# A change to a kernel

A Trainium2 kernel in raw Bass. Each change is traced through the code before it is run; then its result is given, and at the end why.

## The inputs

From the reference program:

~~~python
D_MODEL = 2048
BATCH = 1
SEQ = 256
DEPTH = 2
HEAD_DIM = 64
A_Q_HEADS = D_MODEL // (2 * HEAD_DIM)
A_KV_HEADS = 2
A_WINDOW = 128
B_HEADS = D_MODEL // (2 * HEAD_DIM)
C_HEADS = D_MODEL // HEAD_DIM
C_PAIRS = ((128, 1), (512, 4), (2048, 16))
BLOCK = 128
D_FF = ((8 * D_MODEL // 3 + 255) // 256) * 256
N_EVEN = (DEPTH + 1) // 2
N_ODD = DEPTH // 2
EVEN_IN = (A_Q_HEADS + 2 * A_KV_HEADS + 3 * B_HEADS) * HEAD_DIM
EVEN_OUT = (A_Q_HEADS + B_HEADS) * HEAD_DIM
ODD_IN = 3 * C_HEADS * HEAD_DIM
ODD_OUT = C_HEADS * HEAD_DIM
RMS_EPS = 1e-6
kernel_name = 'hybrid_swa_sink_stickbreak_dilated'
_drawn_inputs = setup_inputs
def setup_inputs(seed: int = 0) -> dict:
    key = jax.random.key(seed)
    ks = jax.random.split(key, 15)
    def normal(k, shape, scale):
        return jax.random.normal(k, shape, jnp.float32) * scale
    out_scale = (2.0 * DEPTH) ** -0.5
    return {
        'x': normal(ks[0], (BATCH, SEQ, D_MODEL), 1.0),
        'attn_norm': 1.0 + normal(ks[1], (DEPTH, D_MODEL), 0.1),
        'ffn_norm': 1.0 + normal(ks[2], (DEPTH, D_MODEL), 0.1),
        'even_w_in': normal(ks[3], (N_EVEN, D_MODEL, EVEN_IN), D_MODEL ** -0.5),
        'even_q_norm': 1.0 + normal(ks[4], (N_EVEN, HEAD_DIM), 0.1),
        'even_k_norm': 1.0 + normal(ks[5], (N_EVEN, HEAD_DIM), 0.1),
        'even_sinks': normal(ks[6], (N_EVEN, A_Q_HEADS), 0.5),
        'even_w_out': normal(ks[7], (N_EVEN, EVEN_OUT, D_MODEL), EVEN_OUT ** -0.5 * out_scale),
        'odd_w_in': normal(ks[8], (N_ODD, D_MODEL, ODD_IN), D_MODEL ** -0.5),
        'odd_q_norm': 1.0 + normal(ks[9], (N_ODD, HEAD_DIM), 0.1),
        'odd_k_norm': 1.0 + normal(ks[10], (N_ODD, HEAD_DIM), 0.1),
        'odd_w_out': normal(ks[11], (N_ODD, ODD_OUT, D_MODEL), ODD_OUT ** -0.5 * out_scale),
        'ffn_w_gate': normal(ks[12], (DEPTH, D_MODEL, D_FF), D_MODEL ** -0.5),
        'ffn_w_up': normal(ks[13], (DEPTH, D_MODEL, D_FF), D_MODEL ** -0.5),
        'ffn_w_down': normal(ks[14], (DEPTH, D_FF, D_MODEL), D_FF ** -0.5 * out_scale),
    }
def setup_inputs(seed=0):
    import zlib
    import numpy as np
    out = dict(_drawn_inputs(seed))
    spreads = {}
    factors = {'even_q_norm': 6.21,
     'even_k_norm': 5.646,
     'even_sinks': 23.683,
     'odd_q_norm': 4.162,
     'odd_k_norm': 4.096}
    for name, (base, spread) in spreads.items():
        noise = np.random.default_rng([zlib.crc32(name.encode()), seed]).standard_normal(out[name].shape)
        drawn = base * np.exp(spread * noise) if base else spread * noise
        out[name] = __import__('jax').numpy.asarray(drawn.astype(out[name].dtype))
    for name, factor in factors.items():
        out[name] = (out[name] * factor).astype(out[name].dtype)
    return out
~~~

## The kernel

This version passes the check below. Parts that the changes do not touch are left out, as marked.

~~~python
from contextlib import ExitStack, contextmanager
import numpy as np
import concourse.bass as bass
from concourse import mybir
F32 = mybir.dt.float32
F32R = mybir.dt.float32r
U16 = mybir.dt.uint16
ALU = mybir.AluOpType
ACT = mybir.ActivationFunctionType
AX_X = mybir.AxisListType.X
P = 128
HD = 64
GROUP = 8
NB = 512
CHUNK = 4 * NB
HALF = CHUNK // 2
RAW = 4
SPLIT = 4
AHEAD = 3
EPS = 1e-6
NEG = -1e30
S384 = 3 * P
BODY = ("seven", "eight", "eight", "seven", "eight", "eight", "eight", "eight")
PARTS = {"seven": ("two", "one", "sums_a", "sums_b"), "eight": ("pair", "pair")}
KINDS = tuple(kind for of in BODY for kind in PARTS[of])
FIRST_K = 4
SEVENS = tuple((FIRST_K + i) % len(BODY) for i, of in enumerate(BODY) if of == "seven")
def ends_of_use(body):
    at, out = 0, []
    for of in body:
# ... lines 31 to 38 left out
class Count:
    def __init__(self):
        self.c, self.per, self.i = 0, 0, None
    def past(self, n):
        return self.i is not None or self.c >= n
    def value(self, more=0, unit=1):
        at = (self.c + more) * unit
        return at if self.i is None else self.i * (self.per * unit) + at
    def slot(self, ring, more=0):
        assert self.per % ring == 0
        return (self.c + more) % ring
    def turn(self, ring, more=0, plus=0, unit=1):
        at = ((self.c + more) // ring + plus) * unit
        return at if self.i is None else self.i * (self.per // ring * unit) + at
class Counts:
    def __init__(self):
        self.half = Count()
        self.chunk = Count()
        self.made = Count()
        self.raw = Count()
# ... lines 59 to 64 stand in the diff
        self.xT = Count()
        self.rms = Count()
        self.norm = Count()
        self.qkT = Count()
        self.turn = Count()
        self.on_pe = Count()
        self.x_turn = Count()
        self.pair = Count()
        self.hT = Count()
        self.kt = Count()
        self.sets = [Count(), Count()]
# ... lines 76 to 82 stand in the diff
        with eng.Fori(0, rounds) as i:
            for v, k in every:
                v.i, v.per = (i, k) if k else (None, 0)
            yield i
            for (v, k), c in zip(every, start):
                assert v.c in (c, c + k), (v.c, c, k)
                v.i, v.c, v.per = None, c + rounds * k, 0
def steps_at(slots, k):
    at, pairs, lag = slots
# ... lines 92 to 115 left out
    for j, (at, merge) in enumerate(CHAINS_A):
# ... lines 117 to 119 left out
    at = 4 * g
# ... lines 121 to 131 left out
def make_constants(n_a, n_c):
# ... lines 133 to 149 left out
    bias = np.stack([np.float32(2.0 ** (-8.0 * (h + 1) / n)) * -np.maximum(dist, 0.0) + mask for h, n, mask in masked])
    bias = bias.reshape(len(masked) // 2, 2, P, S384).transpose(0, 2, 1, 3)
    return np.concatenate([v.astype(np.float32) for v in parts.values()], 1), \
        {n: v.shape[1] for n, v in parts.items()}, bias.astype(np.float32)
def decoder_kernel(nc, widths, x_in, attn_norm, ffn_norm, even_w_in, even_q_norm, even_k_norm, even_sinks,
# ... lines 155 to 157 left out
    FF = w_gate.shape[2]
    MT = SEQ // P
    KT = D // P
    JB = D // NB
    XQ = 3
    FB = FF // NB
# ... lines 164 to 169 left out
    OFF, at = {}, 0
# ... lines 171 to 178 left out
    with ExitStack() as ctx:
        def sb(name, shape, dt, stack=ctx):
            return stack.enter_context(nc.sbuf_tensor(name, shape, dt))
        def sem(name):
            return ctx.enter_context(nc.semaphore(name))
        sb("to_2k", [P, 480], F32)
        raw = sb("raw", [P, RAW, CHUNK], F32)
        w_hi = sb("w_hi", [P, SPLIT, HALF], F32R)
        w_lo = sb("w_lo", [P, SPLIT, HALF], F32R)
        xT_hi = sb("xT_hi", [P, KT, SEQ], F32R)
# ... lines 189 to 195 stand in the diff
            hT = sb("hT", [P, FK, SEQ], F32, s1)
            silu_g = sb("silu_g", [P, MT, NB], F32, s1)
            hid = sb("hid", [P, MT, NB], F32, s1)
            words = sb("words", [P, 2, MT, NB], U16, s1)
# ... lines 200 to 208 stand in the diff
        k_nat = sb("k_nat", [P, MT, NB], F32)
        v_nat = sb("v_nat", [P, MT, NB], F32)
        qT = sb("qT", [P, 4, SEQ], F32)
        kT = sb("kT", [P, 4, SEQ], F32)
# ... lines 213 to 215 left out
        s_buf = sb("s_buf", [P, 2, S384], F32)
        p_buf = sb("p_buf", [P, 2, S384], F32)
        t_buf = sb("t_buf", [P, 2, S384], F32)
        with ExitStack() as s3:
            p_words = sb("p_words", [P, 2, 2, 2, S384], U16, s3)
# ... lines 221 to 229 stand in the diff
        x_wordsT = (n_wordsT[:, :, :, :, :], q_wordsT)
        c = {n: sb(n, [P, w], F32) for n, w in widths.items()}
        ident = c["ident"]
        gains = sb("gains", [P, 2 * 2 * KT], F32)
# ... lines 234 to 248 left out
        work = [work_all[:, i, :] for i in range(4)]
        down_bank = [acc[0:2], acc[2:4], work[0:2], work[2:4]]
        one_g, six, five = acc[0], acc[2], acc[3]
# ... lines 252 to 257 stand in the diff
        first_loaded = sem("first_loaded")
        third_loaded = sem("third_loaded")
        zeros_made = sem("zeros_made")
# ... lines 261 to 266 left out
        lo_ready = sem("lo_ready")
# ... lines 268 to 274 left out
        xT_ready = sem("xT_ready")
# ... lines 276 to 336 left out
        def for_cut(t):
            return t[:, :].unsqueeze(1).unsqueeze(1).broadcast_to([P, 2, 2, P])
        def load_x(eng, j):
            eng.dma_start(x[:, :, j * NB:(j + 1) * NB],
                          x_in[0].rearrange("(m p) n -> p m n", p=P)[:, :, j * NB:(j + 1) * NB]
                          ).then_inc(x_loaded[j], 16)
        def taken_out(eng, n):
# ... lines 344 to 358 stand in the diff
            raw_halves = {"plain": 1, "pair": 1, "one": 2}.get(kind, 0)
# ... lines 360 to 365 stand in the diff
            n = Counts()
            e.n = n
            norm_a = e.norm_a
# ... lines 369 to 378 left out
            def norm_b(t):
                e.norm_b(t)
                n.norm.c += 1
            def qkT(src, dst, gain, gone=0):
# ... lines 383 to 390 left out
            def nat_words(src, plain=False):
# ... lines 392 to 416 left out
            def block(acc_set, src=(xT_hi, xT_lo), extra=None, first=False, added=None, then="plain"):
                x0 = n.xT.c // JB * JB if n.xT.c % JB else n.xT.c - JB
                for k in range(8):
                    half(hi=then if k + AHEAD >= 8 else "plain", lo=then if k + AHEAD - 1 >= 8 else "plain",
                         src=src, kts=(2 * k, 2 * k + 1), acc_set=acc_set, start=k == 0, stop=k == 7,
# ... lines 422 to 430 left out
            def rms(step):
# ... lines 432 to 451 left out
            def out_projection(gain, kind):
                src = (oT_hi, oT_lo)
# ... lines 454 to 488 left out
            def feed_forward(layer):
# ... lines 490 to 515 left out
                        e.hidden_turn()
                    if k == 7:
                        e.hidden(j)
                        n.hT.c += 1
# ... lines 520 to 527 stand in the diff
                    kinds = 2 * len(ks) * ("pair",) + ahead
                    for i in range(2 * len(ks)):
                        kt = 2 * ks[0] + i
                        half(hi=kinds[i + AHEAD], lo=kinds[i + AHEAD - 1], kt=kt, start=kt == 0, held=held and kt == 0,
                             first_sets=kt == 2 and not held, stop=stop and kt == KT - 1, direct_stop=not stop and kt == 2 * SEVENS[-1] - 1)
                        extra(i)
                def seven(f):
                    kinds = PARTS["seven"] + AHEAD * ("pair",)
                    for i in range(len(PARTS["seven"])):
                        last = f == len(SEVENS) - 1
                        if last and i == 2:
                            e.direct_out(1)
# ... lines 540 to 552 stand in the diff
                            e.hidden_turn()
                    def tail(i):
                        if i == 0:
# ... lines 556 to 562 stand in the diff
                    seven(1)
# ... lines 564 to 571 stand in the diff
                def last_chunk(i):
                    if i == 1:
                        e.hidden_words()
                    if i == 2:
# ... lines 576 to 586 left out
                def rows(at, tiles=4, start=False):
# ... lines 588 to 703 left out
        class Steps:
            def __init__(self, begin=nothing, first_tiles=nothing, second_high=nothing, second_turn=nothing, keep_busy=nothing, first_split=nothing, half=nothing, evacuate=nothing,
                         evacuate_kv=nothing, xT=nothing, norm_a=nothing, norm_b=nothing, qkT=nothing,
                         attend=nothing, partial=nothing, residual=nothing, down_residual=nothing,
                         squares=nothing, rms=nothing, gate=nothing, up=nothing, hidden_words=nothing,
                         hidden_turn=nothing, hidden=nothing, stage=nothing, nat_words=nothing,
                         nat_merge=nothing, nat_scale=nothing, key_merge=nothing,
                         x_words=nothing, x_merge=nothing, x_take=nothing,
                         x_forms=nothing, sums=nothing, direct_out=nothing, mix=nothing):
                self.n, self.begin, self.keep_busy, self.first_split = None, begin, keep_busy, first_split
                self.first_tiles, self.second_high, self.second_turn = first_tiles, second_high, second_turn
                self.half, self.evacuate, self.evacuate_kv, self.xT = half, evacuate, evacuate_kv, xT
                self.norm_a, self.norm_b, self.qkT, self.attend = norm_a, norm_b, qkT, attend
                self.partial, self.residual, self.down_residual = partial, residual, down_residual
                self.squares, self.rms = squares, rms
                self.gate, self.up, self.hidden, self.stage = gate, up, hidden, stage
                self.hidden_words, self.hidden_turn = hidden_words, hidden_turn
                self.nat_words, self.nat_merge, self.nat_scale = nat_words, nat_merge, nat_scale
                self.key_merge, self.x_words, self.x_merge, self.x_take = key_merge, x_words, x_merge, x_take
                self.x_forms, self.sums, self.direct_out, self.mix = x_forms, sums, direct_out, mix
        block = ctx.enter_context(nc.Block())
        @block.sync
        def _(sp):
            n = Counts()
            def chunk(src, tiles=None):
                if n.chunk.past(RAW):
                    sp.wait_ge(lo_ready, n.half.value(2 * (1 - RAW)))
                s = n.chunk.slot(RAW)
                dst = raw[:, s, :]
                if tiles:
                    dst = dst.rearrange("p (t n) -> p t n", t=tiles)
                sp.dma_start(dst, src).then_inc(raw_loaded[s], 16)
                n.chunk.c += 1
                n.half.c += 2
            def pair_chunk(layer, k, cols, halves, freed):
                sp.wait_ge(lo_ready, n.half.value(-freed))
# ... lines 740 to 748 stand in the diff
            def columns(w, cols, which=range(KT // 4), after=None):
                wv = w.rearrange("(c t p) n -> c p t n", t=4, p=P)
                for k in which:
                    chunk(wv[k][:, :, cols], 4)
                    if after and k in after:
                        after[k]()
            turned, turned_nat, turned_x = Count(), Count(), Count()
            def turn_nat():
                turned_nat.c += 1
                sp.wait_ge(n_split, turned_nat.c)
                if turned_nat.c > 1:
                    sp.wait_ge(n_merged, 2 * (turned_nat.c - 1))
                if turned_x.c:
                    sp.wait_ge(x_merged, 2 * turned_x.c)
                sp.dma_start_transpose(n_wordsT[:, :, :, :, :].rearrange("p w m t q -> p (w m t) q"),
                                       n_words.rearrange("p w m n -> p (w m n)")).then_inc(n_turned, 16)
            def turn_x(j):
                turned_x.c += 1
                sp.wait_ge(x_split, turned_x.c)
                if j < 2:
                    sp.wait_ge(n_merged, 2 * turned_nat.c)
                if turned_x.c > 2:
                    sp.wait_ge(x_merged, 2 * (turned_x.c - 2))
# ... lines 772 to 775 left out
            def turn_weights():
                turned.c += 1
                b = (turned.c - 1) % 2
                sp.wait_ge(p_split, turned.c)
                if turned.c > 2:
                    sp.wait_ge(pt_merged, 2 * (turned.c - 2))
# ... lines 782 to 786 left out
            def load_bias(s):
                if s >= 2:
                    sp.wait_ge(max_made, s - 1)
                sp.dma_start(bias[:, s % 2, :, :], bias_in[s]).then_inc(bias_loaded[s % 2], 16)
            def after(turns, chunks):
                return {k: turns[c] for k, c in chunks if c in turns}
            def out_projection(w, turns={}):
                for which in (range(3), [3]):
                    for j in range(JB):
                        first = 3 * j if len(which) == 3 else 12 + j
                        columns(w, slice(j * NB, (j + 1) * NB), which,
                                after(turns, [(k, first + i) for i, k in enumerate(which)]))
            def feed_forward(layer):
                columns(w_gate[layer], slice(0, NB), after={1: lambda: turn_x(0), 2: lambda: turn_x(1), 3: lambda: turn_x(2)})
                columns(w_up[layer], slice(0, NB))
                ends, whole = ends_of_use(BODY)
                begins = [at - 2 for at in ends]
                for k in range(FIRST_K):
                    pair_chunk(layer, k, slice(NB, 2 * NB), 2, 2 * (RAW - 1))
                with n.loop(sp, FB - 2, chunk=8, up=8, half=whole) as j:
                    for i, of in enumerate(BODY):
                        k = (FIRST_K + i) % len(BODY)
                        freed = begins[i] - ends[i - RAW] + (whole if i < RAW else 0)
                        pair_chunk(layer, k, bass.ds(j * NB + (NB if k >= FIRST_K else 2 * NB), NB), len(PARTS[of]), freed)
                for k in range(FIRST_K, KT // 2):
                    pair_chunk(layer, k, slice((FB - 1) * NB, FB * NB), 2, 2 * (RAW - 1))
                with n.loop(sp, FK // 4 - 1, chunk=4, half=8) as j:
                    for t in range(4):
                        chunk(w_down[layer][bass.ds(j * (4 * P) + t * P, P), :])
                for t in (FK - 4, FK - 3):
                    chunk(w_down[layer][t * P:(t + 1) * P, :])
                rest = w_down[layer][(FK - 2) * P:, :].rearrange("(t p) n -> p t n", p=P)
                for b in range(2):
                    chunk(rest[:, :, b * HALF:(b + 1) * HALF], 2)
            load_x(sp, 0)
            sp.dma_start(ident[:, :], consts[:, OFF["ident"]:OFF["ident"] + P]).then_inc(gain_loaded, 16)
            first = even_w_in[0].rearrange("(c t p) n -> c p t n", t=2, p=P)
            def half_load(h, loaded):
                sp.dma_start(raw[:, h // 2, (h % 2) * HALF:(h % 2 + 1) * HALF].rearrange("p (t n) -> p t n", t=2),
                             first[h][:, :, 0:NB]).then_inc(loaded, 16)
# ... lines 827 to 841 left out
            for name in BIG:
                sp.dma_start(c[name][:, :], consts[:, OFF[name]:OFF[name] + widths[name]]).then_inc(big_loaded, 16)
# ... lines 844 to 860 left out
            for j in range(JB):
                for m in range(MT):
                    sp.wait_ge(result_ready, j * MT + m + 1)
                    sp.dma_start(out[0, m * P:(m + 1) * P, j * NB:(j + 1) * NB],
                                 x[:, m, j * NB:(j + 1) * NB]).then_inc(stored, 16)
            sp.wait_ge(stored, 16 * JB * MT)
        @block.gpsimd
        def _(pool):
            def begin():
# ... lines 870 to 877 left out
                pool.dma_start(sinks[:, :], even_sinks[0:1, :].broadcast_to([P, NA])).then_inc(const_loaded, 16)
                pool.wait_ge(const_loaded, 16 * CONSTS)
            def rms():
                pool.wait_ge(msq_ready, e.n.rms.value(1))
                pool.tensor_tensor(rstd[:, :], msq[:, :], c["half"][:, 0:MT], ALU.pow).then_inc(rstd_ready, 1)
            def norm_b(t):
                pool.wait_ge(hsum_ready, e.n.norm.value(1))
                w = GROUP if t is k_dup else MT * GROUP
                pool.tensor_tensor(hrstd[:, 0:w], hsum[:, 0:w], c["half"][:, 0:w], ALU.pow).then_inc(hrstd_ready, 1)
            def nat_words(src, plain):
# ... lines 888 to 892 left out
                else:
                    pool.wait_ge(normed, n.norm.value())
                if n.turn.c:
                    pool.wait_ge(n_turned, 16 * n.turn.c)
                if n.x_turn.c:
                    pool.wait_ge(x_merged, 2 * n.x_turn.c)
                pairs = src[:, :, :].rearrange("p m n -> p (m n)").bitcast(U16).rearrange("p (n w) -> p n w", w=2)
# ... lines 900 to 906 stand in the diff
            def split(kind="plain"):
                n = e.n
                if n.made.i is None and n.made.c >= HALVES:
                    return
                s, r = n.made.slot(SPLIT), n.raw.slot(2 * RAW)
                if n.made.i is None and n.made.c in (0, 2):
                    act.wait_ge(third_loaded if n.made.c else first_loaded, 16)
                elif kind in ("plain", "pair", "two"):
                    act.wait_ge(raw_loaded[r // 2], n.raw.turn(2 * RAW, plus=1, unit=16))
# ... lines 916 to 925 stand in the diff
                for r, g in ((0, attn_norm), (2 * KT, ffn_norm)):
                    act.dma_start(s_buf[r:r + 2 * KT, 0, 0:P],
                                  g.rearrange("l (t p) -> (l t) p", p=P)).then_inc(gain_loaded, 16)
# ... lines 929 to 932 left out
            def evacuate(dst, acc_set, pairs):
                n = e.n
                act.wait_ge(half_used, n.half.value())
                act.wait_ge(rstd_ready, n.rms.value())
                if dst is v_nat:
                    act.wait_ge(o_done, n.pair.value(pairs))
                elif n.turn.c:
                    act.wait_ge(n_split, n.turn.c)
                    if n.x_turn.c:
                        act.wait_ge(x_merged, 2 * n.x_turn.c)
                elif n.qkT.past(1):
                    act.wait_ge(qkT_done, n.qkT.value())
# ... lines 945 to 947 left out
            def nat_merge(dst, w, turn, scored):
                if w == 0:
                    act.wait_ge(n_turned, 16 * turn)
# ... lines 951 to 956 left out
            def x_merge(j, turn):
                n, b = e.n, (turn - 1) % 2
                act.wait_ge(x_turned[b], 16 * ((turn + 1) // 2))
# ... lines 960 to 967 left out
            def x_take(gain, j, turn):
                b = (turn - 1) % 2
                act.wait_ge(x_merged, 2 * turn)
# ... lines 971 to 976 left out
            def nat_scale(by, turn):
                act.wait_ge(n_merged, 2 * turn)
# ... lines 979 to 1006 left out
            def squares(j, ready):
# ... lines 1008 to 1012 left out
                if n.rms.c or j:
                    act.wait_ge(sumsq_ready, n.rms.c * JB + j)
# ... lines 1015 to 1019 left out
            def qkT(src, dst, gain, gone):
                act.wait_ge(qkT_done, e.n.qkT.value(1))
# ... lines 1022 to 1031 left out
            def attend(what, j, gone, kind, kt0, slope, kv, scored=None):
# ... lines 1033 to 1036 left out
                if what == "hi":
# ... lines 1038 to 1040 left out
                    dst = oT_hi[:, bass.ds(kt0 + j, 1), :].rearrange("p a (m q) -> p (a m) q", m=MT)
                    act.activation(dst, out_banks(j), ACT.Copy).then_inc(ohi_ready, 1)
# ... lines 1043 to 1060 left out
                if what == "score":
# ... lines 1062 to 1064 left out
                    for b in range(2):
                        for m, (lo, hi) in enumerate(((0, P), (P, S384))):
                            last = act.activation(p_buf[:, b, lo:hi], s_buf[:, b, lo:hi], ACT.Exp,
                                                  bias=nmax[:, b, m:m + 1], accum_out=den[:, b, m:m + 1])
# ... lines 1069 to 1072 left out
                if (what, kind) == ("qk", "stick"):
# ... lines 1074 to 1080 left out
                    act.activation(s_buf[:, :, :], s_buf[:, :, :], ACT.Ln, bias=1.0).then_inc(log_ready, 1)
            def gate(acc_set, banks):
                n = e.n
                act.wait_ge(half_used, n.half.value())
                act.wait_ge(rstd_ready, n.rms.value())
                if n.sets[1].past(1):
                    act.wait_ge(acc_free[1], n.sets[1].value())
# ... lines 1088 to 1090 left out
            def x_forms(k):
                if k == 4:
                    act.wait_ge(form_made, 3 * e.n.ffn.value())
                    act.activation(form_hi[:, :, :, :], forms, ACT.Copy).then_inc(fhi_ready, 1)
            def direct_out(i):
                n = e.n
                if i == 0:
                    act.wait_ge(words_ready, n.hT.value(1))
                    act.wait_ge(acc_free[1], n.sets[1].value())
# ... lines 1100 to 1107 left out
            def mix(i):
                n = e.n
                if i == 0:
                    act.wait_ge(wordsT_loaded, n.hT.value(unit=16))
                    act.wait_ge(half_used, n.half.value(-1))
                    act.activation(shared[:, 0, :], one_g, ACT.Copy).then_inc(one_out, 1)
                if i in (2, 4):
                    m = i // 2 - 1
                    act.wait_ge(mixed, n.mix.value(unit=MT) + m + 1)
# ... lines 1117 to 1139 left out
        def _(dve):
            def split(kind="plain"):
                n = e.n
                if n.made.i is None and n.made.c >= HALVES:
# ... lines 1144 to 1167 stand in the diff
                if k == 0:
                    dve.wait_ge(xT_ready, n.xT.value())
                    for f, of in enumerate(SEVENS):
                        last = dve.tensor_tensor(xs_sum[:, f, :, :], xT_hi[:, 2 * of:2 * of + 2, :].bitcast(F32),
                                                 xT_lo[:, 2 * of:2 * of + 2, :].bitcast(F32), ALU.add)
# ... lines 1173 to 1178 left out
                if k == 2:
                    dve.wait_ge(form_made, 3 * done - 2)
                    dve.tensor_tensor(forms[:, :, 3, :], forms[:, :, 2, :], xs_sum[:, :, 1, P:SEQ], ALU.add).then_inc(form_made, 1)
                    dve.wait_ge(form_made, 3 * done - 1)
                    dve.tensor_tensor(forms[:, :, 0, :], xs_sum[:, :, 1, 0:P], forms[:, :, 3, :], ALU.subtract).then_inc(form_made, 1)
                if k == 5:
                    dve.wait_ge(fhi_ready, done)
                    dve.tensor_tensor(form_lo[:, :, :, :], forms, form_hi[:, :, :, :].bitcast(F32), ALU.subtract).then_inc(flo_ready, 1)
            def mix(i):
                n = e.n
                made, t = n.mix.value(unit=2), n.mix.value(unit=MT)
                if i == 1:
                    dve.wait_ge(half_used, n.half.value(-i - 1))
                    dve.wait_ge(direct_free, n.direct.value(unit=4))
                    dve.wait_ge(one_out, n.mix.value(1))
                    dve.tensor_tensor(shared[:, 0, :], shared[:, 0, :], six, ALU.subtract).then_inc(mix_made, 1)
                    dve.tensor_tensor(silu_g[:, 0, :], one_g, silu_g[:, 0, :], ALU.add).then_inc(mixed, 1)
                if i == 2:
                    dve.wait_ge(mix_made, made + 1)
                    dve.tensor_tensor(shared[:, 1, :], shared[:, 0, :], five, ALU.add).then_inc(mix_made, 1)
                if i == 3:
                    dve.wait_ge(mix_made, made + 2)
                    dve.tensor_tensor(silu_g[:, 1, :], shared[:, 1, :], silu_g[:, 1, :], ALU.add).then_inc(mixed, 1)
                if i == 5:
                    dve.tensor_tensor(hid[:, :, :], acc_all[:, 1:2, :].broadcast_to([P, MT, NB]), hid[:, :, :],
                                      ALU.add).then_inc(acc_free[1], 1)
                if i == 6:
                    dve.wait_ge(acc_free[1], n.sets[1].value(1))
                    dve.tensor_tensor(hid[:, :, :], hid[:, :, :], shared, ALU.subtract).then_inc(mix_two, 1)
                if i == 7:
                    dve.wait_ge(mix_two, n.mix.value(1))
# ... lines 1210 to 1215 left out
            def begin():
# ... lines 1217 to 1225 left out
            def nat_words(src, plain):
# ... lines 1227 to 1229 left out
                dve.wait_ge(normed, n.norm.value())
                if n.turn.c:
                    dve.wait_ge(n_turned, 16 * n.turn.c)
# ... lines 1233 to 1243 left out
            def key_merge(dst, w, turn, scored):
                if w == 0:
                    dve.wait_ge(n_turned, 16 * turn)
# ... lines 1247 to 1252 left out
            def x_words(j):
# ... lines 1254 to 1256 left out
                if j < 2:
                    dve.wait_ge(n_turned, 16 * n.turn.c)
# ... lines 1259 to 1264 left out
            def x_merge(j, turn):
                n, b = e.n, (turn - 1) % 2
                dve.wait_ge(x_turned[b], 16 * ((turn + 1) // 2))
# ... lines 1268 to 1273 left out
            def x_take(gain, j, turn):
                b = (turn - 1) % 2
                for t in range(4):
                    kt = 4 * j + t
                    if t % 2 == 0:
                        dve.wait_ge(xhi_ready, e.n.xT.value(unit=2) + t // 2 + 1)
# ... lines 1280 to 1284 left out
            def xT_low(gain, j, needs, pair):
                for t in range(0 if e.n.xT.c else 2, 4):
                    kt = 4 * j + t
                    if t % 2 == 0:
                        dve.wait_ge(xhi_ready, e.n.xT.value(unit=2) + t // 2 + 1)
# ... lines 1290 to 1294 left out
            def rms():
                k = e.n.rms.value(1)
                dve.wait_ge(sumsq_ready, k * JB)
                dve.tensor_reduce(msq[:, :], sumsq[:, :, :], AX_X, ALU.add).then_inc(sum_made, 1)
                dve.wait_ge(sum_made, k)
                dve.tensor_scalar(msq[:, :], msq[:, :], 1.0 / D, EPS, ALU.mult, ALU.add).then_inc(msq_ready, 1)
            def norm_a(t):
# ... lines 1302 to 1306 left out
                if e.n.turn.c:
                    dve.wait_ge(n_turned, 16 * e.n.turn.c)
                dve.tensor_tensor(sqv, v, v, ALU.mult).then_inc(sq_made, 1)
                dve.wait_ge(sq_made, k)
                dve.tensor_reduce(hsum[:, 0:w], sqv, AX_X, ALU.add).then_inc(hsum_made, 1)
                dve.wait_ge(hsum_made, k)
                dve.tensor_scalar(hsum[:, 0:w], hsum[:, 0:w], 1.0 / HD, EPS, ALU.mult, ALU.add).then_inc(hsum_ready, 1)
            def norm_b(t):
                v = heads_view(t)
                w = v.shape[1]
                dve.wait_ge(hrstd_ready, e.n.norm.value(1))
                dve.tensor_tensor(v, v, hrstd[:, 0:w].unsqueeze(2).broadcast_to([P, w, HD]),
                                  ALU.mult).then_inc(normed, 1)
            def attend(what, j, gone, kind, kt0, slope, kv, scored=None):
# ... lines 1321 to 1323 left out
                if what == "lo":
                    dve.wait_ge(ohi_ready, pair)
                    at = bass.ds(kt0 + j, 1)
                    halves = "p a (m q) -> p (a m) q"
# ... lines 1328 to 1331 left out
                if (what, kind) == ("mid", "stick"):
                    dve.wait_ge(mid_done, pair - NA // 2)
                    dve.wait_ge(o_done, n.pair.value(j))
                    dve.tensor_tensor(cut(score_banks(j)), cut(score_banks(j)), for_cut(c["b_mask"]),
                                      ALU.add).then_inc(s_ready, 1)
# ... lines 1337 to 1358 left out
                if (what, kind) == ("scale", "soft"):
                    dve.wait_ge(p_made, soft)
                    if kv is not None:
                        dve.tensor_tensor(den[:, :, :], den[:, :, :], sink_e[:, :, :], ALU.add).then_inc(den_made, 1)
# ... lines 1363 to 1410 left out
            def down_residual(j, behind):
                n = e.n
                final = n.x.c >= 3 * JB
                halves = n.x.c // (2 * JB) * 2 + j // 2
# ... lines 1415 to 1427 left out
            def up(acc_set, banks):
# ... lines 1429 to 1459 left out
            e = Steps(begin=begin, first_tiles=first_tiles, second_turn=lambda: xT_low(0, 1, None, None),
                      first_split=first_split, half=lambda lo, **w: split(lo), x_forms=x_forms,
                      sums=make_sums, mix=mix, evacuate_kv=evacuate_kv, xT=xT_low,
                      rms=rms, norm_a=norm_a, norm_b=norm_b, attend=attend, partial=partial,
# ... lines 1464 to 1468 left out
        def _(pe):
# ... lines 1470 to 1473 left out
            def begin():
# ... lines 1475 to 1507 left out
            def eight_half(kt, start, stop, direct_stop, held, first_sets):
# ... lines 1509 to 1513 left out
                for w in (1, 0):
                    wh, wl = (t[:, s, w * NB:(w + 1) * NB] for t in (w_hi, w_lo))
                    for m in range(MT):
                        if held and (w, m) != (0, 0):
                            pe.wait_ge(direct_free, n.direct.value(unit=4) - {(1, 0): 3, (1, 1): 1, (0, 1): 0}[w, m])
                        rows = slice(m * P, (m + 1) * P)
# ... lines 1520 to 1522 left out
            def half(src=None, kts=None, acc_set=None, start=False, stop=False, width=NB, needs=None,
# ... lines 1524 to 1532 left out
                if down is None:
# ... lines 1534 to 1539 left out
                    for a, kt in enumerate(kts):
                        wh, wl = (w[:, s, a * width:(a + 1) * width] for w in (w_hi, w_lo))
                        for m in range(MT):
                            rows = slice(m * P, (m + 1) * P)
                            last = three(acc[2 * acc_set + m][:, 0:width], src[0][:, kt, rows], src[1][:, kt, rows],
                                         wh, wl, start and a == 0, stop and a == len(kts) - 1)
                else:
# ... lines 1547 to 1550 left out
                    for b in range(2):
                        wh, wl = (w[:, s, b * NB:(b + 1) * NB] for w in (w_hi, w_lo))
                        for m in range(MT):
                            rows = slice(m * P, (m + 1) * P)
# ... lines 1555 to 1577 left out
            def qkT(src, dst, gain, gone):
# ... lines 1579 to 1588 left out
            def attend(what, j, gone, kind, kt0, slope, kv, scored=None):
                n = e.n
                pair = n.pair.value(j + 1)
                rows = [slice(b * HD, (b + 1) * HD) for b in range(2)]
# ... lines 1593 to 1662 left out
def kernel(**inputs):
# ... lines 1664 to 1668 left out
    consts, widths, bias = make_constants(inputs['even_sinks'].shape[1], inputs['x'].shape[2] // HD)
# ... lines 1670 to 1678 left out
~~~

## The check

Each version is built for the chip and then run in the instruction-level simulator with its race detector on. The run must end, and the outputs must be finite and agree with the reference within bounds. A version can fail by a data race, a semaphore race, a deadlock, NaN or inf, wrong values, a read of memory that it has not written, or a refusal by the build. The simulator fills memory that was never written with NaN and refuses most reads of bytes that still belong to an earlier tile.

## Change 1, to the kernel above

~~~diff
--- before.py
+++ after.py
@@ -59,6 +59,7 @@
         self.up = Count()
         self.sums = Count()
         self.mix = Count()
+        self.unit = Count()
         self.direct = Count()
         self.ffn = Count()
         self.x = Count()
@@ -76,7 +77,7 @@
     @contextmanager
     def loop(self, eng, rounds, sets=(0, 0), **per):
         known = {"half": self.half, "chunk": self.chunk, "made": self.made, "raw": self.raw, "up": self.up,
-                 "sums": self.sums, "mix": self.mix, "direct": self.direct, "norm": self.norm, "qkT": self.qkT, "pair": self.pair,
+                 "sums": self.sums, "mix": self.mix, "unit": self.unit, "direct": self.direct, "norm": self.norm, "qkT": self.qkT, "pair": self.pair,
                  "hT": self.hT, "kt": self.kt}
         every = [(v, per.get(k, 0)) for k, v in known.items()] + list(zip(self.sets, sets))
         start = [v.c for v, _ in every]
@@ -189,7 +190,7 @@
         xT_lo = sb("xT_lo", [P, KT, SEQ], F32R)
         x = sb("x", [P, MT, D], F32)
         with ExitStack() as s0:
-            sums = sb("sums", [P, 4, NB], F32, s0)
+            near = sb("near", [P, 2, 2, NB], F32, s0)
         with ExitStack() as s1:
             stage_hi = sb("stage_hi", [P, 4, SEQ], F32R, s1)
             stage_lo = sb("stage_lo", [P, 4, SEQ], F32R, s1)
@@ -200,9 +201,10 @@
             wordsT = sb("wordsT", [P, 2, MT, 4, P], U16, s1)
             form_hi = sb("form_hi", [P, len(SEVENS), 4, P], F32R, s1)
             form_lo = sb("form_lo", [P, len(SEVENS), 4, P], F32R, s1)
+            far = sb("far", [P, 2, NB], F32, s1)
         shared = words[:, :, :, :].rearrange("p w m n -> p (w m n)").bitcast(F32).rearrange("p (m n) -> p m n", n=NB)
-        xs_sum = sums[:, 0:2, :].rearrange("p f (t s) -> p f t s", t=2)
-        forms = sums[:, 2:4, :].rearrange("p f (c q) -> p f c q", q=P)
+        xs_sum = near[:, 0, :, :].rearrange("p f (t s) -> p f t s", t=2)
+        forms = near[:, 1, :, :].rearrange("p f (c q) -> p f c q", q=P)
         oT_hi = sb("oT_hi", [P, KT, SEQ], F32R)
         oT_lo = sb("oT_lo", [P, KT, SEQ], F32R)
         q_nat = sb("q_nat", [P, MT, NB], F32)
@@ -221,9 +223,9 @@
         t_hi = sb("t_hi", [P, 2, S384], F32R)
         t_lo = sb("t_lo", [P, 2, S384], F32R)
         p_wordsT = sb("p_wordsT", [P, 2, 2, 2, S384], U16)
-        bias = sb("bias", [P, 2, 2, S384], F32)
         t_two = sb("t_two", [P, 2, S384], F32)
         tri_r = sb("tri_r", [P, P], F32R)
+        bias = sb("bias", [P, 2, 2, S384], F32)
         n_wordsT = sb("n_wordsT", [P, 2, MT, 4, P], U16)
         q_wordsT = q_nat[:, :, :].rearrange("p m n -> p (m n)").bitcast(U16).rearrange(
             "p (w m t q) -> p w m t q", w=2, m=MT, t=4)
@@ -252,6 +254,8 @@
         four = acc[1]
         raw_loaded = [sem(f"raw_loaded{i}") for i in range(RAW)]
         up_loaded = [sem(f"up_loaded{i}") for i in range(4)]
+        near_loaded = [sem(f"near_loaded{i}") for i in range(2)]
+        near_added = [sem(f"near_added{i}") for i in range(2)]
         sums_made = sem("sums_made")
         x_summed, form_made, fhi_ready, flo_ready = sem("x_summed"), sem("form_made"), sem("fhi_ready"), sem("flo_ready")
         direct_free, one_out, mix_made, mix_two, mixed, gated = sem("direct_free"), sem("one_out"), sem("mix_made"), sem("mix_two"), sem("mixed"), sem("gated")
@@ -344,15 +348,16 @@
             for free, taken in zip(acc_free, n.sets):
                 if taken.past(1):
                     eng.wait_ge(free, taken.value())
-        def split_views(kind, s, r):
+        def split_views(kind, s, r, unit):
             chunk = raw[:, r // 2, :]
             if kind == "two":
                 return HALF, chunk[:, HALF:CHUNK]
             if kind == "one":
                 return NB, chunk[:, NB:HALF]
-            if kind in ("sums_a", "sums_b"):
-                at = 0 if kind == "sums_a" else 2
-                return HALF, sums[:, at:at + 2, :].rearrange("p a n -> p (a n)")
+            if kind == "sums_a":
+                return HALF, far[:, :, :].rearrange("p a n -> p (a n)")
+            if kind == "sums_b":
+                return HALF, near[:, unit, :, :].rearrange("p a n -> p (a n)")
             return HALF, chunk[:, (r % 2) * HALF:(r % 2 + 1) * HALF]
         def split_over(n, kind):
             n.made.c += 1
@@ -360,6 +365,8 @@
             n.raw.c += raw_halves
             if kind != "plain":
                 n.up.c += raw_halves
+            if kind == "sums_b":
+                n.unit.c += 1
         TURNS_B = ((19, (31, 32), 35, q_nat, qT, NA // 2), (32, (38, 39), None, k_nat, kT, NA // 2),
                    (41, (53, 54), 55, q_nat, qT, NA // 2 + PAIRS), (49, (56, 57), None, k_nat, kT, NA // 2 + PAIRS))
         def walk(eng, e):
@@ -520,8 +527,8 @@
                 def stage(kt, slot):
                     e.stage(kt, slot)
                     n.kt.c += 1
-                def make_sums(step, f, more):
-                    e.sums(step, f, more)
+                def make_sums(step, j, more):
+                    e.sums(step, j, more, layer)
                     if step == 2:
                         n.sums.c += 1
                 def eights(ks, ahead, extra, stop=False, held=False):
@@ -540,13 +547,13 @@
                         half(hi=kinds[i + AHEAD], lo=kinds[i + AHEAD - 1], part=i, f=f, layer=layer)
                         if last and i in (1, 2):
                             e.direct_out(2 * i - 2)
-                def sums_ahead(i):
+                def sums_ahead(j, i):
                     if i in (4, 5, 6):
-                        make_sums(i - 4, 0, 1 if i == 4 else 0)
+                        make_sums(i - 4, j, 1 if i == 4 else 0)
                 def body(j, more):
                     def middle(i):
                         if i < 3:
-                            make_sums(i, 1, 1 if i == 0 else 0)
+                            make_sums(i, j, 1 if i == 0 else 0)
                         if i == 2:
                             e.hidden_words()
                         if i == 3:
@@ -556,7 +563,7 @@
                             e.hidden(j)
                             n.hT.c += 1
                         if more:
-                            sums_ahead(i)
+                            sums_ahead(j + 1, i)
                         e.mix(i)
                     seven(0)
                     eights((5, 6), PARTS["seven"][:AHEAD], middle)
@@ -564,8 +571,8 @@
                     n.direct.c += 1
                     eights(range(FIRST_K), PARTS["seven"][:AHEAD] if more else AHEAD * ("pair",), tail, held=True)
                     n.sets[1].c += 2
-                eights(range(FIRST_K), PARTS["seven"][:AHEAD], sums_ahead)
-                with n.loop(eng, FB - 3, half=len(KINDS), made=len(KINDS), raw=16, up=16, sums=2, mix=1, direct=1, sets=(0, 2),
+                eights(range(FIRST_K), PARTS["seven"][:AHEAD], lambda i: sums_ahead(0, i))
+                with n.loop(eng, FB - 3, half=len(KINDS), made=len(KINDS), raw=16, up=16, sums=2, unit=2, mix=1, direct=1, sets=(0, 2),
                             hT=1) as j:
                     body(j, True)
                 body(FB - 3, False)
@@ -740,9 +747,18 @@
                 s, u = n.chunk.slot(RAW), n.up.slot(RAW)
                 dst = raw[:, s, :].rearrange("p (t w n) -> p w t n", t=2, w=2)
                 rows = slice(2 * k * P, (2 * k + 2) * P)
-                for w, of, loaded in ((1, w_gate, raw_loaded[s]), (0, w_up, up_loaded[u])):
-                    sp.dma_start(dst[:, w, :, :],
-                                 of[layer][rows, cols].rearrange("(t p) n -> p t n", p=P)).then_inc(loaded, 16)
+                sp.dma_start(dst[:, 1, :, :],
+                             w_gate[layer][rows, cols].rearrange("(t p) n -> p t n", p=P)).then_inc(raw_loaded[s], 16)
+                if k not in SEVENS:
+                    sp.dma_start(dst[:, 0, :, :],
+                                 w_up[layer][rows, cols].rearrange("(t p) n -> p t n", p=P)).then_inc(up_loaded[u], 16)
+                else:
+                    a, b = (slice((2 * k + t) * P, (2 * k + t + 1) * P) for t in range(2))
+                    f = SEVENS.index(k)
+                    sp.dma_start(dst[:, 0, 1, :], w_up[layer][b, cols]).then_inc(up_loaded[u], 16)
+                    sp.wait_ge(flo_ready, layer + 1)
+                    sp.dma_start(near[:, f, 0, :], w_gate[layer][a, cols]).then_inc(near_loaded[f], 16)
+                    sp.dma_start(near[:, f, 1, :], w_up[layer][b, cols]).then_inc(near_loaded[f], 16)
                 n.chunk.c += 1
                 n.up.c += 1
                 n.half.c += halves
@@ -900,7 +916,15 @@
                 for w in range(2):
                     last = pool.tensor_copy(n_words[:, w, :, :].rearrange("p m n -> p (m n)"), pairs[:, :, w])
                 last.then_inc(n_split, 1)
-            e = Steps(begin=begin, rms=rms, norm_b=norm_b, nat_words=nat_words)
+            def add_near(step, j, more, layer):
+                if step == 0:
+                    f, at = e.n.sums.slot(2), 2 * SEVENS[e.n.sums.slot(2)] * P
+                    pool.wait_ge(near_loaded[f], e.n.sums.turn(2, plus=1, unit=32))
+                    pool.nop(nofuse=True)
+                    pool.dma_start(near[:, f, :, :],
+                                   w_up[layer][at:at + P, bass.ds(j * NB + NB, NB)].unsqueeze(1).broadcast_to([P, 2, NB]),
+                                   accum_op=ALU.add).then_inc(near_added[f], 16)
+            e = Steps(begin=begin, rms=rms, norm_b=norm_b, nat_words=nat_words, sums=add_near)
             walk(pool, e)
         @block.scalar
         def _(act):
@@ -916,10 +940,10 @@
                 if kind in ("pair", "two"):
                     act.wait_ge(up_loaded[n.up.slot(2 * RAW) // 2], n.up.turn(2 * RAW, plus=1, unit=16))
                 if kind in ("sums_a", "sums_b"):
-                    act.wait_ge(sums_made, n.sums.value(unit=3))
+                    act.wait_ge(sums_made, n.sums.value(unit=2))
                 if n.made.past(SPLIT):
                     act.wait_ge(half_used, n.made.value(1 - SPLIT))
-                out, src = split_views(kind, s, r)
+                out, src = split_views(kind, s, r, n.unit.slot(2))
                 act.activation(w_hi[:, s, 0:out], src, ACT.Copy).then_inc(hi_ready, 1)
                 split_over(n, kind)
             def begin():
@@ -1144,24 +1168,23 @@
                     return
                 s, r = n.made.slot(SPLIT), n.raw.slot(2 * RAW)
                 dve.wait_ge(hi_ready, n.made.value(1))
-                out, src = split_views(kind, s, r)
+                out, src = split_views(kind, s, r, n.unit.slot(2))
                 dve.tensor_tensor(w_lo[:, s, 0:out], src, w_hi[:, s, 0:out].bitcast(F32), ALU.subtract).then_inc(lo_ready, 1)
                 split_over(n, kind)
-            def make_sums(step, f, more):
+            def make_sums(step, j, more, layer):
                 n = e.n
                 assert (n.raw.c + more) % 2 == 0
+                f = n.sums.slot(2)
                 chunk = raw[:, n.raw.slot(2 * RAW, more) // 2, :].rearrange("p (b n) -> p b n", n=NB)
-                if step == 0:
-                    dve.wait_ge(lo_ready, n.made.value((-7, -3)[f]))
-                    dve.wait_ge(flo_ready, n.ffn.value())
+                if step == 1:
+                    dve.wait_ge(lo_ready, n.made.value(-(7, 3)[f] - 1))
+                    dve.wait_ge(near_added[f], n.sums.turn(2, plus=1, unit=16))
                     dve.wait_ge(raw_loaded[n.raw.slot(2 * RAW, more) // 2], n.raw.turn(2 * RAW, more, plus=1, unit=16))
                     dve.wait_ge(up_loaded[n.up.slot(2 * RAW, more) // 2], n.up.turn(2 * RAW, more, plus=1, unit=16))
-                    dve.tensor_tensor(sums[:, 2:4, :], chunk[:, 1:3, :],
-                                      chunk[:, 0:1, :].broadcast_to([P, 2, NB]), ALU.add).then_inc(sums_made, 1)
-                else:
-                    dve.wait_ge(sums_made, n.sums.value(unit=3) + step)
-                    out, a, b = ((1, sums[:, 2, :], chunk[:, 2, :]), (0, sums[:, 1, :], chunk[:, 3, :]))[step - 1]
-                    dve.tensor_tensor(sums[:, out, :], a, b, ALU.add).then_inc(sums_made, 1)
+                    dve.tensor_tensor(far[:, 1, :], near[:, f, 0, :], chunk[:, 2, :], ALU.add).then_inc(sums_made, 1)
+                if step == 2:
+                    dve.wait_ge(sums_made, n.sums.value(unit=2) + 1)
+                    dve.tensor_tensor(far[:, 0, :], far[:, 1, :], chunk[:, 3, :], ALU.add).then_inc(sums_made, 1)
             def x_forms(k):
                 n = e.n
                 done = n.ffn.value()
~~~

### Trace

1. The hunks in order.
 - `Counts` gains `unit`.
 - `loop` learns `unit`.
 - `sums` [P,4,NB] in `s0` becomes `near` [P,2,2,NB], also 8 KiB.
 - `far` [P,2,NB], 4 KiB, joins `s1`. `xs_sum` and `forms` become views of `near[:, 0]` and `near[:, 1]`.
 - `bias` moves behind `t_two` and `tri_r`.
 - Semaphores `near_loaded[2]` and `near_added[2]` appear.
 - `split_views` takes `unit`: `sums_a` reads `far`, `sums_b` reads `near[:, unit]`.
 - `split_over` counts `unit`.
 - `make_sums`, `sums_ahead` and `body` pass the block index `j`; the walk's loop gets `unit=2`.
 - `pair_chunk` loads gate always, and for `k in SEVENS` only the second row tile of up, plus two `near` loads.
 - Pool gets `add_near`, an accumulating DMA.
 - ACT's `sums_made` unit goes from 3 to 2. DVE's `make_sums` has two adds instead of three.

2. Layout. D_FF is 5632, so FB = 11 and FK = 44. The members of `s1` are 4+4+44+4+4+4+4+4+4 = 76 KiB, and `far` takes 76 to 80 KiB. `near` lies at the start, under `stage_hi` and `stage_lo` (4 KiB each), because `s0` closes before `s1` opens. The `oT_hi` buffer starts there too. Does `far` fall on something live? After `s1` closes: oT 32 KiB, q/k/v_nat and qT/kT 20, the unseen lines 213 to 215 (X), s/p/t_buf 9, t_hi/t_lo 6 and p_wordsT 6. `t_two` therefore starts at 73+X and `bias` at 76.5+X. X is left out, so where `far` lands is not decided here.

3. Arithmetic of a seven. A chunk is "(t w n)" with w=0 up and w=1 gate, so its blocks are up_a, gate_a, up_b, gate_b. `near[:, f]` is loaded with (gate_a, up_b), and the pool adds up_a to both. Then `far[1]` = gate_a+up_a+up_b and `far[0]` = that + gate_b. The old code had `sums[2]`, `sums[3]` = (gate_a, up_b)+up_a, then `sums[1]` and `sums[0]`: the same values. A seven's other parts are `two` (blocks 2 and 3) and `one` (block 1). Block 0 of raw is no longer read in a seven, so omitting it there is sound.

4. Is the pool DMA legal? The Trainium skill's DMA page gives accumulation to the GpSimd queue only, which is where it is issued, and lets a source repeat. The destination names each element once. It also warns that an accumulate must wait for the earlier DMA on the same bytes; `pool.wait_ge(near_loaded[f], e.n.sums.turn(2, plus=1, unit=32))` is meant for that. In layer 0, first trip, turn is 0, so it waits 32, which is two loads of 16. This holds for the first trip.

5. Reuse of `near[f]` in a middle trip. SEVENS: BODY has seven at 0 and 3, so k = 4 and 7. A load for k=4 of the next block follows `sp.wait_ge(lo_ready, n.half.value(-freed))`, which frees the raw slot used four chunks earlier (k=0). Chunk k=0 is consumed after both sevens of the previous block, so the DVE has read `near` by then, and each `lo_ready` follows ACT's `hi_ready`. The wait on `near_added` precedes those DVE reads. The steady state is ordered.

6. First loads against `forms`. `sp.wait_ge(flo_ready, layer + 1)` stands before both `near` loads. `flo_ready` follows `fhi_ready`, which covers ACT's read of `forms`, and the DVE subtract itself. This closes for the layer-0 start. The flag comes from the `x_forms` steps and needs none of the new loads, so no cycle appears.

7. `far` reuse: step 1 waits `n.made.value(-(7, 3)[f] - 1)`. For f=0 the old wait sat at i=4 with -7; one half later it is -8, the same absolute count. ACT then waits `n.sums.value(unit=2)`, two increments per sum. Closed.

8. How many times is k=4 loaded, and how often consumed as a seven? SP runs `n.loop(sp, FB - 2, ...)`, 9 rounds with k=4..7 at blocks 1 to 9, and then `for k in range(FIRST_K, KT // 2): pair_chunk(layer, k, slice((FB - 1) * NB, FB * NB), 2, ...)` for block 10. That is 10 loads per f. The walk does FB-3 = 8 looped bodies plus `body(FB - 3, False)`, which is 9 sevens per f. Block 10 has halves = 2, whereas a seven has four parts. In `eights`, `stop=stop and kt == KT - 1` can hold only if k=7 runs as an eight. So block 10 is processed as eights, with kind `pair`.

9. What does block 10 read? A `pair` split reads halves of raw through `chunk[:, (r % 2) * HALF:(r % 2 + 1) * HALF]`, block 0 included. For k=4 and 7, `pair_chunk` tests only `if k not in SEVENS`, not the use as an eight, so up_a is never loaded. The slot was last filled four chunks earlier: k=0 for k=4, k=3 for k=7. The up product of the last 512 columns then takes two of its 16 row tiles from the wrong rows. The values are finite and wrong in both layers.

10. What else does block 10 do? Its k=4 and k=7 calls also issue two DMAs each into `near[:, f]`, raising `near_loaded[f]` from 288 to 320. The only wait on `near_loaded` is in `add_near`, which in layer 0 goes up to turn 8, value 288. The semaphore is new, so no unseen line of the older code waits for the tenth pair. Those bytes are `stage_hi` and `stage_lo`, which the down projection of the same layer writes through `stage`. No semaphore links that write to the completion of the tenth loads. Later SP DMAs on the same queue do not help: the Trainium skill's DMA page says two DMAs through the same engine are not ordered in completion.

11. Layer 1: `n.sums` is 18 at the first `add_near`, so turn is 9 and the wait is (9+1)*32 = 320. Layer 0 left `near_loaded[0]` at 320 already. The wait passes without layer 1's own first load. The pool's accumulating DMA into `near[:, 0]` is then unordered with SP's loads into the same bytes, and with the DVE writes and reads of `xs_sum` there. Each later trip also waits one load too few. This is a second unordered pair, independent of `stage`.

12. Remaining places. `bass.ds(j * NB + NB, NB)` with j=8 gives block 9, in bounds. `n.unit` advances at `sums_b` twice per body, matching `unit=2`. The `up_loaded` count is one DMA of 16 per chunk in both branches, so ACT's wait still meets.

13. Weighing. Three faults follow from treating k=4 and k=7 of the last block as sevens: stale up weights, tenth `near` loads that nothing awaits before `stage` writes those bytes, and layer 1's waits on `near_loaded` being satisfied one load early. The stale weights show only in the final comparison. The unordered accesses are met during the run, first at layer 0's `stage` writes and again at layer 1's accumulate. The forecast is a data race on `near`, with wrong values as what would remain if the detector let it pass.

Verdict before the run: it fails with a data race (chance of passing: 3 in 100).

### Result

The version failed with a data race.

~~~text
RaceCondition: Single-core race (core 0)
READ(near) without proper synchronization with prior op WRITE(near) which is DVE instruction #1418, but this READ is only synchronized with DVE instructions through #1416. The current op is SDMA packets on SWDGE queue 0 (qPoolDynamic) engines 0,1,2,3,4,5,6,7,8,9,10,11,12,13,14,15 (#28 on engine 0).
Prior Instruction I-5683 : DVE TensorTensor wait:S[xT_ready]>=16 out=[dt.float32@near_set:[[2048, 128], [1, 512]]] in=[dt.float32@xT_hi_set+2048:[[4096, 128], [1, 512]], dt.float32@xT_lo_set+2048:[[4096, 128], [1, 512]]] op=AluOpType.add 
Current Instruction I-1008 :  PL DMACopy out=[dt.float32@near_set:[[2048, 128], [512, 2], [1, 512]]] in=[dt.float32@in_ffn_w_up_dram_set+17302016:[[5632, 128], [0, 2], [1, 512]]] queue=qPoolDynamic mode=Copy oob_is_err=True cce_op=AluOpType.add single_packet=False ant_dge_precooked=False  update:S[near_added0]+=16
~~~

## Trying a fix

Step 11 found this. Source offset 17302016 is layer 1, row 1024, column 512: `add_near` for f=0. Its wait for 320 is met by layer 0's tenth load, so `near` still belongs to DVE #1418. The branch `if k not in SEVENS:` (steps 8 to 10) must follow the chunk's use.

~~~diff
--- before.py
+++ after.py
@@ -750,5 +750,5 @@
                 sp.dma_start(dst[:, 1, :, :],
                              w_gate[layer][rows, cols].rearrange("(t p) n -> p t n", p=P)).then_inc(raw_loaded[s], 16)
-                if k not in SEVENS:
+                if halves == len(PARTS["eight"]):
                     sp.dma_start(dst[:, 0, :, :],
                                  w_up[layer][rows, cols].rearrange("(t p) n -> p t n", p=P)).then_inc(up_loaded[u], 16)
~~~

Only chunks passed with four halves now load `near`. Each layer raises `near_loaded[f]` by 9 * 32 = 288, so layer 1's wait for 320 needs its own first pair, which follows `flo_ready` of 2. Block 10 gets both up tiles, and nothing lands under `stage_hi` and `stage_lo`. `up_loaded` still gains 16 per chunk. The remaining risk is a hidden fault later in layer 1 or in the unseen part of the layout, which seems small. Chance of passing: 86 in 100.

The patched version passed the check.

The run confirms the cure: nine pairs of `near` loads per f and layer, and both up tiles in block 10. It was not run on a chip. The branch is what the change lacked, adds no wait and gives up nothing of it. The forecast's "nothing lands under `stage_hi` and `stage_lo`" holds for block 10 only: blocks 1 to 9 still load there. The one line serves k=4 and k=7 alike.

## Why change 1 failed

The deciding rule comes from the code: a wait on a counting semaphore passes once the count is reached, whoever raised it. A count carried from one layer to the next orders the next layer's accumulate only if the number waited for takes in every load that the earlier layer made and the new pair as well. Before the change no DMA loaded the sums: the DVE alone made them, behind its own wait on `flo_ready`.

A chip would be harmed as well: the Trainium skill says a plain DMA's write that lands inside an accumulate is lost, as SP's load into `near` may here, and the tail reads stale up weights on any schedule. Not run on a chip.

The trace in hindsight. The forecast was right in kind. Step 11 decided it, with the wait for 320 and the `xs_sum` writes; step 8 supplied ten loads against nine sevens.

Step 13's "first at layer 0's `stage` writes" is false: the first report is layer 1's accumulate against I-5683.

Step 10's "No semaphore links that write" rested on the left-out body of `stage`. The run did not report that pair. Step 10 also passed over the Trainium skill's statement that a semaphore increment lands only after all earlier writes of its SDMA engine. A wait for the full count of a later SP load that runs on all 16 engines would therefore cover the tenth pair, so its "do not help" is too strong.

Step 9's stale up weights follow from the code, but the failing run stopped before showing them. The patched version has neither the tenth loads nor the missing up rows. It passed with the layout unchanged, though step 2's X stays left out.

To carry over. When a loader picks its form by tile index, check that every call, the tail block included, is consumed in that form. Count the increments left by one layer against the first wait of the next.
